# A change to a kernel

A Trainium2 kernel in raw Bass. Each change is traced through the code before it is run; then its result is given, and at the end why.

## The inputs

From the reference program:

~~~python
D_MODEL = 1024
BATCH = 1
SEQ = 512
DEPTH = 2
HEAD_DIM = 64
GRID_W = 64
MEM_LEN = 256
Q_BLOCK = 128
ROPE_THETA = 10000.0
EPS = 1e-6
NEG = -1e30
A_HEADS = 8
A_KV_HEADS = 2
B_HEADS = 8
B_KV_HEADS = 2
B_WINDOW = 128
C_HEADS = 8
C_Q_RANK = 256
C_KV_RANK = 128
C_NOPE = 64
C_ROPE = 32
C_V = 64
D_HEADS = 8
D_WIN_R = 8
D_WIN_C = 16
X_HEADS = 4
X_HEAD_DIM = 128
D_FF = -(-8 * D_MODEL // (3 * 256)) * 256
AB_SIZES = (A_HEADS * HEAD_DIM, A_KV_HEADS * HEAD_DIM, A_KV_HEADS * HEAD_DIM,
            B_HEADS * HEAD_DIM, B_KV_HEADS * HEAD_DIM, B_KV_HEADS * HEAD_DIM)
CD_SIZES = (C_Q_RANK, C_KV_RANK, C_ROPE,
            D_HEADS * HEAD_DIM, D_HEADS * HEAD_DIM, D_HEADS * HEAD_DIM)
IN_AB = sum(AB_SIZES)
IN_CD = sum(CD_SIZES)
MIX_AB = (A_HEADS + B_HEADS) * HEAD_DIM
MIX_CD = C_HEADS * C_V + D_HEADS * HEAD_DIM
DEPTH_2 = 1
N_BRANCH = 3
MIX_W = D_MODEL // 2
RWKV_HEAD = 64
RWKV_HEADS = MIX_W // RWKV_HEAD
RWKV_DECAY_RANK = 64
RWKV_A_RANK = 64
RWKV_G_RANK = 128
def setup_inputs(seed=0):
    out = dict(first_inputs(seed))
    for name, value in second_inputs(seed + 1).items():
        if name != "x":
            out[name + "_2"] = value
    return out
def setup_inputs(seed=0):
    import zlib
    import numpy as np
    out = dict(_drawn_inputs(seed))
    spreads = {}
    factors = {'g_mix': 2.736,
     'g_qa': 8.0,
     'g_ka': 8.0,
     'sink_b': 8.0,
     'g_cq': 8.0,
     'g_ckv': 5.859,
     'rpb_d': 4.681,
     'g_xq': 4.938,
     'g_mem': 3.441,
     'norm_mix_2': 3.113,
     'rw_w_up_2': 3.531,
     'rw_a0_2': 5.598,
     'rw_k_k_2': 64.0,
     'rw_k_a_2': 8.0,
     'rw_ln_w_2': 42.718,
     'rw_ln_b_2': 45.898,
     's5_a_re_2': 64.0,
     's5_a_im_2': 38.792,
     's5_b_re_2': 55.264,
     's5_b_im_2': 55.472,
     's5_c_re_2': 55.024,
     's5_c_im_2': 55.2,
     's5_log_step_2': 40.088,
     's5_b_glu_2': 64.0,
     'gla_norm_2': 7.718,
     'norm_mem_2': 8.0,
     'norm_xattn_2': 8.0,
     'norm_ffn_2': 17.846,
     'ffn_conv_b_2': 18.183,
     'norm_final_2': 7.995}
    for name, (base, spread) in spreads.items():
        noise = np.random.default_rng([zlib.crc32(name.encode()), seed]).standard_normal(out[name].shape)
        drawn = base * np.exp(spread * noise) if base else spread * noise
        out[name] = __import__('jax').numpy.asarray(drawn.astype(out[name].dtype))
    for name, factor in factors.items():
        out[name] = (out[name] * factor).astype(out[name].dtype)
    return out
~~~

## The kernel

This version passes the check below. Parts that the changes do not touch are left out, as marked.

~~~python
from contextlib import ExitStack
from dataclasses import dataclass
from typing import Any, Callable
import numpy as np
import concourse.bass as bass
from concourse import mybir
ALU = mybir.AluOpType
ACT = mybir.ActivationFunctionType
AX = mybir.AxisListType
F32 = mybir.dt.float32
P = 128
S = 512
D = 1024
DT = D // P
# ... lines 15 to 25 left out
RING = 5
def head_pairs(n, half):
    order = []
# ... lines 29 to 41 left out
MIX_ORDER = (0, 1, 2, 3, 4, 5, 6, 7, 8, 9, 12, 13, 10, 11)
# ... lines 43 to 67 left out
def put_cross(w, wq, wkv, wo, paired=False):
# ... lines 69 to 132 left out
    up = np.concatenate([a['gla_gk_up_2'][0], np.zeros((16, 256), np.float32)])
# ... lines 134 to 170 left out
    at, out = 0, {}
# ... lines 172 to 211 left out
    at, out = 0, {}
# ... lines 213 to 253 left out
    def up(self, n=1):
        self.total += n
        return self.sem, n
    def at(self, n):
        return self.sem, self.base + n
# ... lines 259 to 285 left out
        first = min(due, key=lambda d: (d[0], d[1]))
        first[0] = next(first[2], None)
        if first[0] is None:
            due.remove(first)
class S5Tables:
# ... lines 291 to 293 left out
        self.net, self.s = net, net.s
# ... lines 295 to 302 left out
        for dst, src in ((self.small[:, :], self.net.s5_small_d), (self.big[:, :, :], self.net.s5_big_d)):
# ... lines 304 to 321 left out
        for _ in range(8):
# ... lines 323 to 331 left out
        src = self.bb[:, j, :] if j < 2 else self.big[:, j - 2, :]
# ... lines 333 to 336 left out
        s, ps = self.s, self.net.ps
# ... lines 338 to 345 left out
    def dve(self, dve):
        s, n = self.s, 16
        two_pi = 2.0 * np.pi
        hi = 6.28125
        mid = float(np.float32(two_pi - hi) // 2.0 ** -20 * 2.0 ** -20)
        lo = float(two_pi - hi - mid)
        magic = 12582912.0
        ar, ai, _ = (self.small[:, n * j:n * (j + 1)] for j in range(3))
# ... lines 354 to 359 left out
        ts = lambda o, a, x, y, p, q: step(dve.tensor_scalar(o, a, x, y, p, q))
# ... lines 361 to 433 left out
        for k in range(self.LEVELS):
# ... lines 435 to 450 left out
            dve.tensor_tensor(pr, sq[:, 0, :], sq[:, 1, :], ALU.subtract).then_inc(*s['vec'].up())
# ... lines 452 to 473 left out
class Down:
    PAIRS = DT // 2
    def __init__(self, net, top, bottom, kb, gain=None, second=None, banks=None, heads=None, ready=None, ends=False, gained=None):
        p, tag, half = net.place, net.names, top.shape[1]
        net.names += 1
        self.net, self.s, self.top, self.bottom, self.gain, self.second = net, net.s, top, bottom, gain, second
# ... lines 480 to 485 stand in the diff
        self.xsq = p(f'd_xsq{tag}', [P, 2, S], kb[3])
        self.last_sums = p(f'd_last{tag}', [P, 4, S], kb[4]) if ends else None
        net.align(UNIT_BLOCKS)
        self.first = net.block_at // UNIT_BLOCKS
    def done(self, q, n):
        return (len(self.chunks) + 3) * q + len(self.chunks) - 1 + n
    def sums_of(self, g):
        if self.ends and g == len(self.chunks) * self.PAIRS - 1:
# ... lines 494 to 508 stand in the diff
            if n == 0:
                net.await_units(pe, self.first, 0)
            if n == 4 + 4 - 2 * last:
                pe.wait_ge(*self.s['headout'].at(len(self.heads) - 1))
            mm = pe.matmul(self.region(0, at), top[:, n * P:(n + 1) * P], x[:, k, lo], start=(k == 0), stop=False,
                           skip_group_check=True)
            if n == 0:
                net.unit_done(mm, self.first)
        self.filled = cuts[step + 1]
    def pe(self, pe, between=None, before_last=None):
        net, s, ts, sums, first, n_chunks = self.net, self.s, self.ts, self.sums, self.first, len(self.chunks)
        top_x, bottom_x = self.top, self.bottom
        lo, hi = slice(0, 256), slice(256, 512)
        for g in range(n_chunks * (self.PAIRS - self.ends)):
            q, c = divmod(g, n_chunks)
            top, bottom = net.pair_units(first, g)
            sw, ks = self.sums_of(g), range(self.chunks[c].start, self.chunks[c].stop)
# ... lines 526 to 532 left out
            ready = {5: 1, 6: 2, 4: 3, 7: 4}
            net.await_units(pe, first, g)
            if c == 0 and q >= 2:
                pe.wait_ge(*s['d_freed'].at(q - 1))
            elif c == 0 and self.banks:
# ... lines 538 to 544 stand in the diff
                if name in (3, 5, 6, 7) and not summed:
# ... lines 546 to 562 stand in the diff
                        net.unit_done(mm, first + 2 * g + 2)
                    elif g == 0 and n == 0 and j == 0:
                        net.unit_done(mm, first)
                    elif j == len(ks) - 1 and last and n in closes:
                        mm.then_inc(*s['w_p'].up(closes[n]))
                    elif j == len(ks) - 1 and n == 6:
# ... lines 569 to 571 left out
        net.block_at = (first + 2 * n_chunks * self.PAIRS) * UNIT_BLOCKS
        net.unit = first + 2 * n_chunks * self.PAIRS - 1
    LAST_AT = {1: (4, 0), 6: (4, 1), 7: (5, 0), 2: (6, 0), 4: (6, 1), 5: (1, 0), 3: (7, 0)}
    def last_region(self, name):
        bank, j = self.LAST_AT[name]
        return self.net.ps[:, bank, 256 * j:256 * j + 256]
    def last_pair_pe(self, pe, banks):
        net, s, ts, first, chunks = self.net, self.s, self.ts, self.first, self.chunks
        lo, hi, q, ones, ps = slice(0, 256), slice(256, 512), self.PAIRS - 1, net.c('ones'), net.ps
        base, ends = q * len(chunks), len(chunks) - 1
        block_of = lambda w, k: w[:, k * P:(k + 1) * P]
        def product(name, c, w, x, n=None):
            for j, k in enumerate(range(chunks[c].start, chunks[c].stop)):
                opens = c == 0 and j == 0 and name in (1, 2, 3, 5, 7)
                closes = k == chunks[-1].stop - 1
# ... lines 587 to 592 left out
        for c in range(len(chunks)):
            g = base + c
            top, bottom = net.pair_units(first, g)
# ... lines 596 to 617 left out
        net, s, u, v, done, q = self.net, self.s, self.u, self.v, self.done, self.PAIRS - 1
        lo, hi, m, at = slice(0, 256), slice(256, 512), 2 * self.PAIRS - 2, self.last_region
        def add(t, part, y, signal='vec'):
# ... lines 621 to 668 left out
        net = self.net
        dve.scalar_tensor_tensor(out=net.x[:, k, part], in0=net.x[:, k, part], scalar=gain(k), in1=net.root[:, part],
                                 op0=ALU.mult, op1=ALU.mult).then_inc(*self.s['prepared'].up())
    def last_pair_act(self, act, banks):
        net, s, m = self.net, self.s, DT - 2
        lo, hi = slice(0, 256), slice(256, 512)
# ... lines 675 to 683 left out
        act.wait_ge(*s['d_x'].at(n))
        square(m, lo)
        act.wait_ge(*s['d_x'].at(n + 1))
        square(m + 1, lo)
        root(0, lo)
        act.wait_ge(*s['d_x'].at(n + 2))
# ... lines 690 to 693 left out
    def weight_sums(self, dve, g):
        net, s, n_chunks = self.net, self.s, len(self.chunks)
        if 2 <= g < n_chunks * self.PAIRS - self.ends:
            q, c = divmod(g - 2, n_chunks)
            dve.wait_ge(*s['w_p'].at(self.done(q, 4) if c == n_chunks - 1 else self.done(q, 0) - (n_chunks - 2) + c))
        net.await_units(dve, self.first, g)
# ... lines 700 to 709 stand in the diff
        lo, hi = slice(0, 256), slice(256, 512)
        def squares(m):
# ... lines 712 to 721 left out
        def combine(q):
            m = 2 * q
            def add(t, part, y, last=False):
                xt = net.x[:, t, part]
                ins = dve.tensor_tensor(xt, xt, y, ALU.add)
                ins.then_inc(*(s['d_x'] if last else s['vec']).up())
            dve.wait_ge(*s['w_p'].at(done(q, 1)))
            dve.tensor_copy(u[:, :], region(q, 0)).then_inc(*s['vec'].up())
# ... lines 730 to 733 left out
            dve.tensor_tensor(u[:, :], u[:, :], region(q, 1), ALU.add).then_inc(*s['vec'].up())
            dve.wait_ge(*s['w_p'].at(done(q, 2)))
            dve.wait_ge(*s['vec'].now())
            dve.tensor_tensor(v[:, :], u[:, :], region(q, 2), ALU.add).then_inc(*s['vec'].up())
# ... lines 738 to 774 left out
    def act(self, act, between=None):
        net, s, gained = self.net, self.s, self.net.h if self.gained is None else self.gained
# ... lines 777 to 795 left out
        self.net, self.s, self.ps = net, net.s, net.ps
# ... lines 797 to 832 left out
        s, net = self.s, self.net
# ... lines 834 to 842 left out
        s, net = self.s, self.net
        steps, late, own = due
# ... lines 845 to 870 left out
        s, net = self.s, self.net
# ... lines 872 to 936 left out
        s, net = self.s, self.net
        u = self.units[p]
        top, bottom = net.ring[:, u % RING, :], net.ring[:, (u + 1) % RING, :]
# ... lines 940 to 957 left out
        s, ps, lo, hi = self.s, self.ps, slice(0, 256), slice(256, 512)
# ... lines 959 to 1013 left out
        self.net, self.s, self.base = net, net.s, net.s['v_out'].total
        self.early, self.late = ([(net.s['v_p'].at(n), *c) for n, *c in copies] for copies in (early, late))
    def act(self, act, copies):
        for wait, engine, dst, src in copies:
# ... lines 1018 to 1021 left out
        for wait, engine, dst, src in copies:
# ... lines 1023 to 1061 left out
class Net:
# ... lines 1063 to 1069 left out
        self.s.update((n, self.s[other]) for n, other in SHARED.items())
# ... lines 1071 to 1081 left out
        self.ps = ctx.enter_context(nc.psum_tensor('ps', [P, 8, S], F32))
# ... lines 1083 to 1118 left out
    def next_block(self, pe, n=1):
        u, j = divmod(self.block_at, UNIT_BLOCKS)
        if u != self.unit:
            pe.wait_ge(self.arrived[u % RING], 16 * (u // RING + 1))
            self.unit = u
        self.block_at += n
        return self.ring[:, u % RING, j * P:(j + n) * P]
    def release(self, mm):
        if self.s['used'].total < self.unit:
            mm.then_inc(*self.s['used'].up(self.unit - self.s['used'].total))
    unit = stage = 0 - 1
    def contract(self, pe, out, rhs, signal, deferred=False, ready='prepared'):
        for k, r in enumerate(rhs):
            if deferred:
                pe.wait_ge(*self.s[ready].at(k + 1))
            w = self.next_block(pe)
            mm = pe.matmul(out, w, r, start=(k == 0), stop=(k == len(rhs) - 1))
            if k == len(rhs) - 1:
# ... lines 1137 to 1142 stand in the diff
                pe.wait_ge(*self.s['prepared'].at(k + 1))
            w = self.next_block(pe)
            mm = pe.matmul(out, w, r, start=(k == 0), stop=(k == len(rhs) - 1))
            if k == len(rhs) - 1:
                mm.then_inc(*signal.up())
            else:
                self.release(mm)
            yield
    def group_steps(self, pe, bank, rhs, signal, deferred=False, ready='prepared'):
        for k, r in enumerate(rhs):
            if deferred:
                pe.wait_ge(*self.s[ready].at(k + 1))
# ... lines 1155 to 1158 left out
            if k == len(rhs) - 1:
                mm.then_inc(*signal.up())
# ... lines 1161 to 1164 left out
    def contract_tokens(self, pe, outs, lhs, n, signal, between=None):
        self.align(n)
        for k, tiles in enumerate(lhs):
# ... lines 1168 to 1170 left out
            for t, (out, l) in enumerate(zip(outs, tiles)):
                mm = pe.matmul(out, l, w, start=(k == 0), stop=(k == len(lhs) - 1))
                if k == len(lhs) - 1:
                    mm.then_inc(*signal.up())
# ... lines 1175 to 1193 left out
    def residual_pe(self, pe, m, src, part=None):
# ... lines 1195 to 1239 left out
    def cross_inputs(self, out, mem, mem_d, g_mem, g_x, k, v, q, groups):
        s, ps, p = self.s, self.ps, self.place
# ... lines 1242 to 1319 left out
        sums, ts = p(f'q_sums{tag}', [P, 2, 4, S], 0), p(f'x_sums{tag}', [P, 4, 4, 256], 108)
        u, v3, p1 = (p(f'{n}{tag}', [P, 256], 24 + j) for j, n in enumerate(('q_u2', 'q_u3', 'q_p1')))
        self.align(UNIT_BLOCKS)
        first, n_pairs, lo, hi = self.block_at // UNIT_BLOCKS - 2, nh // 2, slice(0, 256), slice(256, 512)
        k_read, v_read = s['k_out'].at(nh), s['v_out'].at(nh // 2)
        bank = lambda i: 4 * (i % 2)
# ... lines 1326 to 1367 left out
        def late_dve(dve, part):
# ... lines 1369 to 1371 left out
            dst = (q[:, nh - 1, lo], q[:, nh - 2, hi])[part]
            dve.tensor_tensor(dst, u[:, :], ps[:, b + 2 + part, 0:256], ALU.add).then_inc(*s['w_c'].up())
        return late_act, late_dve
    def open_scores(self, pe, groups, n):
        g, sets = len(groups[0].q), 4 // len(groups[0].q)
        for u in range(n):
            gr, qt = groups[u // 4], u % 4
            k0, k1 = gr.keys(qt)
            for i in range(len(gr.q[0])):
                for j in range(g):
# ... lines 1382 to 1388 stand in the diff
        n = len(units)
# ... lines 1390 to 1392 left out
        with ExitStack() as ctx:
# ... lines 1394 to 1521 left out
            def _(dve):
# ... lines 1523 to 1567 left out
                for i in range(n + 6):
# ... lines 1569 to 1579 left out
                    if weights and i == n:
                        weights(dve)
                    if p >= 0 and part == 3:
                        dve.wait_ge(*s['weighted'].at(p + 1))
# ... lines 1584 to 1589 stand in the diff
            def _(sync):
                if bias_heads:
                    sync.wait_ge(*evac.turned)
# ... lines 1593 to 1598 left out
    def pair_units(self, first, i):
        u = first + 2 * i
        return self.ring[:, u % RING, :], self.ring[:, (u + 1) % RING, :]
    def await_units(self, engine, first, i):
        for u in (first + 2 * i, first + 2 * i + 1):
            engine.wait_ge(self.arrived[u % RING], 16 * (u // RING + 1))
    def sum_weights(self, dve, top, bottom, out, n, signal):
        s, w = self.s, n * P
        a11, a12, a21, a22 = top[:, 0:w], top[:, 4 * P:4 * P + w], bottom[:, 0:w], bottom[:, 4 * P:4 * P + w]
        s1, s2, s3, s4 = (out[:, j, 0:w] for j in range(4))
        dve.tensor_tensor(s1, a21, a22, ALU.add).then_inc(*s['vec'].up())
        first = s['vec'].now()
        dve.tensor_tensor(s3, a11, a21, ALU.subtract).then_inc(*s['vec'].up())
        dve.wait_ge(*first)
# ... lines 1613 to 1627 stand in the diff
        bank = pair_bank(i) if bank is None else bank
        sw = sums[:, i % 2, :, :]
        lo, hi = slice(0, 256), slice(256, 512)
        a11, a12, a22 = (lambda k: half(top, k)), (lambda k: half(top, 4 + k)), (lambda k: half(bottom, 4 + k))
        sk = lambda j: (lambda k: half(sw[:, j, :], k))
        tk = lambda j: (lambda k: ts[:, j, k, :])
        self.await_units(pe, first, i + 1)
        if i >= 2:
            pe.wait_ge(*s['w_c11'].at(i - 1))
        p1, p6, p7, p5 = (0, a11, lambda k: h[:, k, lo], True), (1, sk(1), tk(1), True), (2, sk(2), tk(2), True), (3, sk(0), tk(0), True)
        p2, p4, p3 = (0, a12, lambda k: h[:, 4 + k, lo], False), (2, a22, tk(3), False), (3, sk(3), lambda k: h[:, 4 + k, hi], False)
        for n, product in enumerate((p1, p6, p7, p5, p2, p4, p3) if i else (p1, p2, p6, p7, p5, p4, p3)):
# ... lines 1640 to 1645 stand in the diff
                    pe.wait_ge(*hold)
            if i == 0 and product in (p6, p7, p5, p4):
                pe.wait_ge(*s['t_sum'].at({p6: 2, p7: 3, p5: 1, p4: 4}[product]))
            if n == 2 and i >= 2:
                pe.wait_ge(*s['w_c'].at(2 * i - 2))
            if product is p2:
                if i:
                    pe.wait_ge(*s['w_u'].at(3 * i + 1))
                else:
                    pe.wait_ge(*s['w_p1'].at(1))
            if product in (p4, p3):
                pe.wait_ge(*s['w_u'].at(3 * i + (2 if product is p4 else 3)))
            for k in range(4):
                if i == 0 and product in (p1, p2):
                    pe.wait_ge(*s['prepared'].at(k + (1 if product is p1 else 5)))
                mm = pe.matmul(ps[:, bank + at, 0:256], w(k), x(k), start=start and k == 0, stop=k == 3, skip_group_check=not start)
                if k == 3:
                    mm.then_inc(*s['w_p'].up())
                elif n == 6 and k == 1:
                    self.unit_done(mm, first + 2 * i + 4)
        self.block_at = (first + 2 * i + 4) * UNIT_BLOCKS
        self.unit = first + 2 * i + 3
    def two_steps(self, pe, i, unit, sums, ts, banks, hold=0):
        s, ps, h = self.s, self.ps, self.h
        top, bottom = self.ring[:, unit % RING, :], self.ring[:, (unit + 1) % RING, :]
        half = lambda w, k: w[:, k * P:(k + 1) * P]
        lo, hi = slice(0, 256), slice(256, 512)
# ... lines 1673 to 1682 left out
        for n, (bank, part, w, x) in enumerate((p1, p6, p7, p5, p2, p4, p3)):
# ... lines 1684 to 1705 left out
        top, bottom = self.ring[:, unit % RING, :], self.ring[:, (unit + 1) % RING, :]
# ... lines 1707 to 1724 left out
        s, ps = self.s, self.ps
# ... lines 1726 to 1735 left out
        s, ps, (a, b) = self.s, self.ps, banks
        lo, hi = slice(0, 256), slice(256, 512)
# ... lines 1738 to 1759 left out
        top, bottom = self.pair_units(first, i + 1)
        self.sum_weights(dve, top, bottom, sums[:, i % 2, :, :], 4, self.s['w_sum'])
    def combine_first(self, dve, i, p1, u, v, c22, bank=None):
        s, ps = self.s, self.ps
# ... lines 1764 to 1773 left out
    def copy_first(self, act, i, p1, bank=None):
# ... lines 1775 to 1779 left out
    def combine_last(self, dve, i, u, c21, c12, bank=None):
        s, ps = self.s, self.ps
# ... lines 1782 to 1786 left out
    def rhs_sums(self, dve, ts):
        s, h = self.s, self.h
        b11, b12, b21, b22 = h[:, 0:4, 0:256], h[:, 0:4, 256:512], h[:, 4:8, 0:256], h[:, 4:8, 256:512]
        t1, t2, t3, t4 = (ts[:, j, :, :] for j in range(4))
        made = s['t_sum'].total - s['t_sum'].base
        dve.tensor_tensor(t1, b12, b11, ALU.subtract).then_inc(*s['t_sum'].up())
        dve.wait_ge(*s['t_sum'].at(made + 1))
        dve.tensor_tensor(t2, b22, t1, ALU.subtract).then_inc(*s['t_sum'].up())
        dve.wait_ge(*s['t_sum'].at(made + 2))
        dve.tensor_tensor(t3, t2, b11, ALU.subtract).then_inc(*s['t_sum'].up())
        dve.tensor_tensor(t4, b21, t2, ALU.subtract).then_inc(*s['t_sum'].up())
    def residual_fill(self, src):
        def fill(pe, step):
# ... lines 1800 to 1804 left out
    def plain_pe(self, pe, src, hg):
        for m in range(DT):
            self.residual_pe(pe, m, src, 1 if m < 4 else None)
        self.align(UNIT_BLOCKS)
        pe.wait_ge(*self.s['x_add'].at(5))
        for k in range(DT):
            pe.wait_ge(*self.s['x_g'].at(k + 1))
            mm = pe.matmul(self.ps[:, 0, :], self.next_block(pe), hg[:, k, :], start=(k == 0), stop=(k == DT - 1))
            if k == DT - 1:
                mm.then_inc(*self.s['projected'].up())
            else:
                self.release(mm)
# ... lines 1817 to 1824 stand in the diff
            self.residual_act(act, m, xsq)
            act.activation(hg[:, m, :], self.x[:, m, :], ACT.Copy, scale=gain(m)).then_inc(*self.s['x_g'].up())
        self.root_act(act, 2)
    def plain_dve(self, dve, gain, xsq, ms, w, first, sums, ts):
# ... lines 1829 to 1838 left out
        self.down = make([[s['w_c11'].at(n + j), s['w_c'].at(2 * (n + j))] for j in range(2)])
# ... lines 1840 to 1842 left out
    def gated(self, src, gain, hid, down, beside=None):
        s, ps, p = self.s, self.ps, self.place
        tag = self.names
        self.names += 1
        sums, ts = p(f'w_sums{tag}', [P, 2, 4, S], 44), p(f'h_sums{tag}', [P, 4, 4, 256], 60)
        u, v, c12, c21, c22 = (p(f'{n}{tag}', [P, 256], 76 + j) for j, n in enumerate(('u2', 'u3', 'c12_', 'c21_', 'c22_')))
        sg, p1 = self.sumsq, p(f'p1_{tag}', [P, 256], 42)
        hg, xsq = p(f'x_gained{tag}', [P, DT, S], 12), p(f'g_xsq{tag}', [P, 2, S], 100)
        ms, w = p(f'g_mean{tag}', [P, S], 104), p(f'g_w{tag}', [P, S], 106)
        first = self.ffn_unit(src)
# ... lines 1853 to 1863 stand in the diff
                        beside.direct_products(pe)
            @block.scalar
            def _(act):
                other = beside.act(act) if beside else iter(())
                self.plain_act(act, xsq, gain, hg)
# ... lines 1869 to 1882 left out
            def _(dve):
                self.plain_dve(dve, gain, xsq, ms, w, first, sums, ts)
                dve.wait_ge(*s['projected'].at(1))
                dve.tensor_tensor(sg[:, :], ps[:, 0, :], self.root[:, :], ALU.mult).then_inc(*s['prescaled'].up())
                dve.wait_ge(*s['projected'].at(2))
# ... lines 1888 to 1917 left out
    def tiles(self, buf, n=None, first=0):
        return [buf[:, i, :] for i in range(first, n or buf.shape[1])]
    def heads_opening(self, q, k, v, groups):
        s, ps, p = self.s, self.ps, self.place
        rope, raw, sq = p('rope_ab', [P, 4, S], 70), p('raw_ab', [P, 3, S], 40), p('sq_ab', [P, 2, S], 46)
        rs, ms, w = p('rs_ab', [P, 2, S], 50), p('ms_ab', [P, 2, S], 54), p('w_ab', [P, S], 58)
        nrm, t1, t2 = p('nrm_ab', [P, 3, S], 60), p('t1_ab', [P, S], 66), p('t2_ab', [P, S], 68)
        hg, xsq = p('x_gained_ab', [P, DT, S], 78), p('xsq_ab', [P, 2, S], 94)
        x_ms, x_w, swapped = p('x_mean_ab', [P, S], 98), p('x_w_ab', [P, S], 100), p('swapped_ab', [P, 3, S], 102)
        tiles = [(self.v('g_qa'), 0, q[:, i, :]) for i in range(4)] + [(self.v('g_ka'), 0, k[:, 0, :])]
        tiles += [(None, 2, q[:, 4 + i, :]) for i in range(4)] + [(None, 2, k[:, 1, :])]
        n, heads, opening = len(tiles), 5, 2
# ... lines 1930 to 1940 left out
        evac = Evacuation(self, [], [(4 if t == 3 else 2 + t // 2 * 2, ('act', 'dve')[t // 2], v[:, t, :], v_half(t)) for t in range(4)])
# ... lines 1942 to 1953 left out
                        self.contract(pe, ps[:, m % 2, :], self.tiles(hg), s['projected'], deferred=m == 0, ready='x_g')
# ... lines 1955 to 2033 left out
                    dve.tensor_tensor(raw[:, m % 3, :], ps[:, m % 2, :], self.root[:, :], ALU.mult).then_inc(*s['opened'].up())
# ... lines 2035 to 2073 left out
    def mixer_ab(self):
# ... lines 2075 to 2083 left out
                             [[(6, 64 * j, 64)] for j in range(2)], [(6, o[:, 4 * m + i, :])], 64 ** -0.5, **kw)
        groups = ([group(0, i, keys=lambda qt: (0, 4)) for i in range(4)]
# ... lines 2086 to 2092 stand in the diff
        q, k, v = p('q_c', [P, 8, S], 0), p('k_c', [P, 8, S], 48), p('v_c', [P, 4, S], 40)
        qd, kd, vd = p('q_d', [P, 4, S], 16), p('k_d', [P, 4, S], 24), p('v_d', [P, 4, S], 32)
        rows = [slice(0, 64), slice(64, 128)]
        out = [q[:, 2 * i, :] for i in range(4)] + self.tiles(qd)
# ... lines 2097 to 2099 left out
        groups = ([group([q[:, 2 * i + j, :] for j in range(2)], [k[:, 2 * i + j, :] for j in range(2)], v, i, 96 ** -0.5)
                        for i in range(4)]
                       + [group([qd[r, i, :] for r in rows], [kd[r, i, :] for r in rows], vd, 4 + i, 64 ** -0.5,
# ... lines 2103 to 2109 stand in the diff
        low, kr = p('low_c', [P, 3, S], 64), p('kr_c', [P, S], 70)
        h, swapped, k_swapped = p('h_c', [P, DT, S], 95), p('swapped_c', [P, 3, S], 111), p('kr_swapped', [P, S], 86)
        t1, t2, sq = p('t1_c', [P, S], 117), p('t2_c', [P, S], 119), p('sq_c', [P, 3, S], 121)
        rope = p('rope_c', [P, 2, S], 132)
        ms, w, c_rs, c_ms = (p(n, [P, S], kb) for n, kb in (('l_mean', 72), ('l_w', 74), ('c_root', 76), ('c_mean', 78)))
        k_rs, k_ms, kraw = (p(n, [P, S], kb) for n, kb in (('k_root', 80), ('k_mean', 82), ('kr_raw', 84)))
        kparts = p('kr_parts', [P, S], 88)
        low_t, hg, hn = self.tiles(low), self.tiles(self.h), self.tiles(h)
# ... lines 2118 to 2121 left out
        evac = Evacuation(self, vd_out[:2], vd_out[2:])
        evac.turned = s['c_mix'].at(8)
        with stage as block:
# ... lines 2125 to 2231 left out
            def _(dve):
# ... lines 2233 to 2261 left out
                def finish(i):
# ... lines 2263 to 2266 left out
                    dve.tensor_tensor(t2[turned, :], swapped[turned, i % 3, :], rope[turned, 1, :], ALU.mult).then_inc(*s['vec'].up())
                    dve.wait_ge(*s['vec'].now())
                    dve.tensor_tensor(q[turned, i, :], t1[turned, :], t2[turned, :], ALU.add).then_inc(*s['c_mix'].up())
# ... lines 2270 to 2284 left out
    def cross(self, out, mem_d, g_mem, g_x, heads_n, dv):
# ... lines 2286 to 2290 left out
        groups = [HeadGroup([[q[:, w * h + i, :] for i in range(w)]], [[k[:, w * h + i, :] for i in range(w)]],
                                  lambda b, j, h=h: [v[:, b, P * (w * h + i):P * (w * h + i + 1)] for i in range(w)],
                                  [[(6 + i, 0, P) for i in range(w)]], [(6 + i, o[:, w * h + i, :]) for i in range(w)],
                                  dv ** -0.5, keys=lambda qt: (0, 2), folded=True) for h in range(heads_n)]
        late = self.cross_inputs(out, mem, mem_d, g_mem, g_x, k, v, q, groups)
        if nh == 4:
            self.attention(groups, 92, 4, None, self.residual_fill(self.tiles(o)), late=late)
# ... lines 2298 to 2304 stand in the diff
        src = self.mixer_ab()
        both, square = self.place('gain_both', [P, DT], 95), self.place('gain_square', [P, DT], 95.125)
        gains = [(lambda k: self.v('g_mix', DT + k),), (lambda k: both[:, k:k + 1], lambda k: square[:, k:k + 1])]
        for i in range(2):
            o = self.cross(src, self.mem_d, lambda k: self.v('g_mem', DT * i + k), lambda k: self.v('g_xq', DT * i + k), 4, P)
            hid = self.place(f'hid{i}', [P, FT, S], 0)
            self.gated(self.tiles(o), lambda k: self.v('g_ffn', DT * i + k), hid,
# ... lines 2312 to 2316 left out
    def rwkv_gates(self, at):
        s, ps = self.s, self.ps
# ... lines 2319 to 2330 left out
        def act_(act, low, sw, a):
            yield at
            for ready in self.low_mixed:
                act.wait_ge(*ready)
# ... lines 2335 to 2345 left out
        s, ps = self.s, self.ps
# ... lines 2347 to 2371 left out
        def blocks(bank, lhs, rhs, signal, across=0):
# ... lines 2373 to 2458 left out
        s, ps = self.s, self.ps
# ... lines 2460 to 3110 left out
    def gla_dve(self, dve, qk, zm, ab, cum, ep, en, pc, att, st, y, sq, ms, w, go):
# ... lines 3112 to 3142 left out
        for c in range(NC):
# ... lines 3144 to 3153 left out
            for j in range(2):
                yc = y[:, j::2, c * CH:(c + 1) * CH]
                ins = dve.tensor_tensor(yc, yc, ps[:, 1 + j, 0:P].rearrange("p (i t) -> p i t", i=2), ALU.add)
# ... lines 3157 to 3190 left out
                def shifted():
                    self.align(UNIT_BLOCKS)
                    self.shift_units = []
                    for i in range(pairs):
                        if i == 0:
                            pe.wait_ge(*self.v_read[1])
                            pe.wait_ge(*self.h_summed)
                        if i == 1:
                            pe.wait_ge(*self.s5_shaped)
                            for j in range(4):
                                if j >= 2:
                                    pe.wait_ge(*s['s5_glu'].at(j - 1))
                                self.contract(pe, ps[:, 2 + j % 2, :], self.tiles(u), s['s5_out'])
                            yield begin(1)
                            pe.wait_ge(*s['g_kt'].at(2))
                        if i >= 2:
                            pe.wait_ge(*s['w_c11'].at(i - 1))
                            pe.wait_ge(*s['w_c'].at(2 * i - 2))
                        self.shift_units.append(self.block_at // UNIT_BLOCKS)
                        for k, _ in enumerate(self.two_steps(pe, i, self.shift_units[i], sums, t_of, banks(i))):
                            yield begin(i) + 0.865 * k
# ... lines 3212 to 3214 left out
                def shifted():
                    for i in range(pairs):
                        if i:
                            yield begin(i) + 3.5
                            self.two_act(act, i, p1[:, :], None, banks(i), 0)
                        yield begin(i) + 8.7
                        self.two_act(act, i, None, pr[:, slot(2 * i), lo], banks(i), 1, s['mixed'].at(2 * i - 2) if i >= 2 else None)
# ... lines 3222 to 3235 left out
                def shifted():
                    dve.wait_ge(*s['pool'].at(1))
                    for part in range(2):
                        self.two_sums(dve, 0, self.shift_units[0], sums, part)
                    for i in range(pairs):
                        a, b = slot(2 * i), slot(2 * i + 1)
                        combine = lambda part: self.two_dve(dve, i, p1[:, :], u2[:, :], u3[:, :], pr[:, a, hi], pr[:, b, lo],
                                                            pr[:, b, hi], banks(i), part)
                        yield begin(i) + 3.9
                        combine(0)
                        yield begin(i) + 7
                        combine(1)
                        if 0 < i < pairs - 1:
                            yield begin(i) + 7.3
                            self.two_sums(dve, i + 1, self.shift_units[i + 1], sums, 0)
                        yield begin(i) + 12.2
                        combine(2)
                        if 0 < i < pairs - 1:
                            self.two_sums(dve, i + 1, self.shift_units[i + 1], sums, 1)
                        yield max(begin(i) + 13, 16)
                        dve.wait_ge(*s['w_c11'].at(i + 1))
                        dve.wait_ge(*s['w_c'].at(2 * i + 2))
                        dve.wait_ge(*s['w_u'].at(3 * i + 3))
                        for n in (2 * i, 2 * i + 1):
                            dve.tensor_tensor(df[:, n % 2, :], pr[:, slot(n), 0:S], pr[:, slot(n), 1:S + 1],
                                              ALU.subtract).then_inc(*s['vec'].up())
                            dve.wait_ge(*s['vec'].now())
                            dve.scalar_tensor_tensor(out=dst[n], in0=df[:, n % 2, :], scalar=self.v('mu', MIX_ORDER[n]),
                                                     in1=pr[:, slot(n), 1:S + 1], op0=ALU.mult, op1=ALU.add).then_inc(*s['mixed'].up())
                        if i == 0:
                            yield 21
                            for part in range(2):
                                self.two_sums(dve, 1, self.shift_units[1], sums, part)
# ... lines 3269 to 3289 left out
    def conv_gated(self, paired, gain, hid, down):
        s, ps, p = self.s, self.ps, self.place
        sums, ts = p('c_sums', [P, 2, 4, S], 44), p('c_h_sums', [P, 4, 4, 256], 60)
# ... lines 3293 to 3295 left out
        hg, ms, w = paired.gained, p('c_mean', [P, S], 104), p('c_w', [P, S], 106)
# ... lines 3297 to 3313 left out
        with self.phase() as block:
            @block.tensor
            def _(pe):
                pe.wait_ge(*freed[2])
                for k in range(DT):
                    pe.wait_ge(*gained[k if k < DT - 2 else DT - 1])
                    mm = pe.matmul(ps[:, 0, :], self.next_block(pe), hg[:, k, :], start=(k == 0), stop=(k == DT - 1))
                    if k == DT - 1:
                        mm.then_inc(*s['projected'].up())
                    else:
                        self.release(mm)
# ... lines 3325 to 3336 stand in the diff
                    t = FT * j + f
                    if f >= 2:
# ... lines 3339 to 3368 left out
            def _(dve):
# ... lines 3370 to 3374 left out
                for j in range(2):
                    dve.wait_ge(*s['projected'].at(j + 1))
                    dve.tensor_tensor(xs[:, 0, j, :], ps[:, j, :], self.root[:, :], ALU.mult).then_inc(*s['copied'].up())
                def shifted(f):
                    dve.wait_ge(*s['scaled'].at(2 * f + 2))
                    if f == 0:
                        dve.wait_ge(*s['copied'].at(2))
                    else:
                        dve.wait_ge(*s['w_c11'].at(f))
                        dve.wait_ge(*s['w_c'].at(2 * f))
                    for lag in (1, 2):
                        for j in range(2):
                            out = cv[:, f % 2, j, lag:S]
                            ins = dve.scalar_tensor_tensor(out=out, in0=xs[:, f % 2, j, 0:S - lag],
                                                           scalar=self.v('conv', (2 - lag) * 2 * FT + FT * j + f), in1=out,
                                                           op0=ALU.mult, op1=ALU.add)
                            ins.then_inc(*s['vec' if lag == 1 else ('conv_gate', 'conv_up')[j]].up())
                        if lag == 1:
                            dve.wait_ge(*s['vec'].now())
                def finish(f):
                    dve.wait_ge(*s['gated'].at(f + 1))
                    dve.wait_ge(*s['conv_up'].at(f + 1))
# ... lines 3397 to 3404 stand in the diff
                        opened = self.open_down(dve, down)
# ... lines 3406 to 3408 left out
                    if i == FT - 2:
                        opened.rhs_sums(dve, 0)
# ... lines 3411 to 3416 left out
    def second_block(self, down, both, square):
# ... lines 3418 to 3426 left out
        paired = self.cross(self.down, self.mem2_d, lambda k: self.v('norm_mem', k), lambda k: self.v('norm_xattn', k), 4, 2 * P)
# ... lines 3428 to 3481 left out
~~~

## The check

Each version is built for the chip and then run in the instruction-level simulator with its race detector on. The run must end, and the outputs must be finite and agree with the reference within bounds. A version can fail by a data race, a semaphore race, a deadlock, NaN or inf, wrong values, a read of memory that it has not written, or a refusal by the build. The simulator fills memory that was never written with NaN and refuses most reads of bytes that still belong to an earlier tile.

## Change 1, to the kernel above

~~~diff
--- before.py
+++ after.py
@@ -480,6 +480,7 @@
         self.banks, self.heads, self.ready = banks, heads, ready
         self.w_ahead, self.t_ahead = 1 if banks or heads or ready else 0, 1 if banks else 0
         self.filled, self.ends, self.x_ready, self.gained = 0, ends, None, gained
+        self.far = bool(heads) and len(heads[-1].dst) == 2
         self.chunks = [slice(k, min(k + 4, half)) for k in range(0, half, 4)]
         self.ts, self.sums = p(f'hid_sums{tag}', [P, 3, half, 256], kb[0]), p(f'd_sums{tag}', [P, 2, 4, S], kb[1])
         self.u, self.v = p(f'd_u2{tag}', [P, 256], kb[2]), p(f'd_u3{tag}', [P, 256], kb[2] + 1)
@@ -494,15 +495,25 @@
             return self.last_sums
         return self.sums[:, (g + 1) % 2, :, :]
     def order(self, q, c):
+        if self.heads and q == 0:
+            return 1, 5, 2, 3, 6, 4, 7
         if c == 0 and (q == 0 or len(self.chunks) > 1):
             return 1, 2, 3, 5, 6, 4, 7
         return 1, 6, 5, 7, 2, 4, 3
     def region(self, q, j):
+        if self.far and q == 1 and j == 0:
+            return self.net.ps[:, 3, 256:512]
         return self.net.ps[:, 4 * (q % 2) + j // 2, 256 * (j % 2):256 * (j % 2) + 256]
     def fill(self, pe, step):
         net, lo, last = self.net, slice(0, 256), len(self.heads[-1].dst)
         cuts = (0, 0, 4, 7) if last == 1 else (0, 2, 4, 6)
         top, _ = net.pair_units(self.first, 0)
+        if step == 2 and self.far:
+            net.await_units(pe, self.first, 1)
+            ahead, _ = net.pair_units(self.first, 1)
+            for k in range(4):
+                pe.matmul(self.region(1, 0), ahead[:, k * P:(k + 1) * P], self.top[:, k, lo], start=(k == 0), stop=False,
+                          skip_group_check=True)
         for n in range(cuts[step], cuts[step + 1]):
             half, k = divmod(n, 4)
             at, x = ((0, self.top), (4, self.bottom))[half]
@@ -538,7 +549,7 @@
                 for read in self.banks[q]:
                     pe.wait_ge(*read)
             order, last = self.order(q, c), c == n_chunks - 1
-            closes = {4: 1, 6: 3} if order[1] == 2 else {1: 1, 3: 1, 5: 1, 6: 1}
+            closes = {4: 1, 6: 3} if order[4] == 6 else {1: 1, 3: 1, 5: 1, 6: 1}
             summed = False
             for n, name in enumerate(order):
                 at, w, x = products[name]
@@ -546,17 +557,21 @@
                     pe.wait_ge(*s['w_sum'].at(g + 1 - self.w_ahead))
                     summed = True
                 if q == 0 and name in ready:
-                    pe.wait_ge(*s['t_sum'].at(4 * (c - self.t_ahead) + ready[name]))
+                    pe.wait_ge(*s['t_sum'].at(4 * (c - self.t_ahead) + ready[name] - (1 if self.heads else 0)))
                 if name == 3 and before_last:
                     before_last(q)
                 if self.heads and g == 0 and name == 2:
                     pe.wait_ge(*net.last_head[1])
+                if self.far and q == 2 and name == 3:
+                    pe.wait_ge(*s['d_x'].at(2))
                 for j, k in enumerate(ks):
-                    if g == 0 and 4 * n + j < self.filled:
+                    if g == 0 and name in (1, 2) and 4 * (name - 1) + j < self.filled:
+                        continue
+                    if self.far and q == 1 and name == 1:
                         continue
                     if self.ready and g == 0 and name in (1, 2):
                         pe.wait_ge(*self.ready[k if name == 1 else 4 + k])
-                    opens = c == 0 and j == 0 and name in (1, 2, 3, 5)
+                    opens = c == 0 and j == 0 and (name in (1, 2, 3, 5) or self.far and q == 1 and name == 6)
                     mm = pe.matmul(self.region(q, at), w(j), x(k), start=opens, stop=last and j == len(ks) - 1,
                                    skip_group_check=True)
                     if n == 6 and j == 1:
@@ -700,10 +715,13 @@
         top, bottom = net.pair_units(self.first, g)
         c = self.chunks[g % n_chunks]
         net.sum_weights(dve, top, bottom, self.sums_of(g), c.stop - c.start, s['w_sum'])
+    def first_difference(self, dve):
+        lo, hi = slice(0, 256), slice(256, 512)
+        dve.tensor_tensor(self.top[:, :, hi], self.top[:, :, hi], self.top[:, :, lo], ALU.subtract).then_inc(*self.s['t_sum'].up())
     def rhs_sums(self, dve, c):
         k, x, y, ts, lo, hi = self.chunks[c], self.top, self.bottom, self.ts, slice(0, 256), slice(256, 512)
         self.net.sum_rhs(dve, [x[:, k, lo], x[:, k, hi], y[:, k, lo], y[:, k, hi]],
-                         [x[:, k, hi], ts[:, 0, k, :], ts[:, 1, k, :], ts[:, 2, k, :]], self.s['t_sum'])
+                         [x[:, k, hi], ts[:, 0, k, :], ts[:, 1, k, :], ts[:, 2, k, :]], self.s['t_sum'], bool(self.heads))
     def dve(self, dve, between=None):
         net, s, n_chunks = self.net, self.s, len(self.chunks)
         u, v, xsq, region, done = self.u, self.v, self.xsq, self.region, self.done
@@ -1137,6 +1155,14 @@
                 mm.then_inc(*signal.up())
             else:
                 self.release(mm)
+    def contract_part(self, pe, out, rhs, signal, ks):
+        for k in ks:
+            w = self.next_block(pe)
+            mm = pe.matmul(out, w, rhs[k], start=(k == 0), stop=(k == len(rhs) - 1))
+            if k == len(rhs) - 1:
+                mm.then_inc(*signal.up())
+            else:
+                self.release(mm)
     def contract_steps(self, pe, out, rhs, signal, deferred=False):
         for k, r in enumerate(rhs):
             if deferred:
@@ -1382,7 +1408,7 @@
                     mm = pe.matmul(self.ps[:, (u % sets) * g + j, 0:(k1 - k0) * P], gr.q[j][i][:, qt * P:(qt + 1) * P],
                                    gr.k[j][i][:, k0 * P:k1 * P], start=(i == 0), stop=(i == len(gr.q[0]) - 1))
             mm.then_inc(*self.s['scored'].up())
-    def attention(self, groups, kb, opened, evac, fill=None, weights=None, late=None):
+    def attention(self, groups, kb, opened, evac, fill=None, weights=None, late=None, parted=None):
         s, ps = self.s, self.ps
         g, sets = len(groups[0].q), 4 // len(groups[0].q)
         units = [(p, qt) for p in range(len(groups)) for qt in range(4)]
@@ -1584,6 +1610,9 @@
                         for at, dst in groups[p].dst:
                             ins = dve.tensor_copy(dst, ps[:, at, :])
                         ins.then_inc(*s['headout'].up())
+                        if parted and p == len(groups) - 2:
+                            dve.wait_ge(*s['headout'].at(p + 1))
+                            parted(dve)
                 self.last_head = len(groups[-1].dst), s['headout'].at(len(groups))
                 self.mem_free = self.last_head[1]
             @block.sync
@@ -1613,15 +1642,15 @@
         dve.tensor_tensor(s2, s1, a11, ALU.subtract).then_inc(*s['vec'].up())
         dve.wait_ge(*s['vec'].now())
         dve.tensor_tensor(s4, a12, s2, ALU.subtract).then_inc(*signal.up())
-    def sum_rhs(self, dve, b, t, signals):
+    def sum_rhs(self, dve, b, t, signals, opened=False):
         s = self.s
         b11, b12, b21, b22 = b
         t1, t2, t3, t4 = t
-        for out, x, y in ((t1, b12, b11), (t2, b22, t1), (t4, b21, t2), (t3, t2, b11)):
+        for out, x, y in ((t1, b12, b11), (t2, b22, t1), (t4, b21, t2), (t3, t2, b11))[int(opened):]:
             if out is not t1 and out is not t3:
                 dve.wait_ge(*signals.now())
             dve.tensor_tensor(out, x, y, ALU.subtract).then_inc(*signals.up())
-    def products_up(self, pe, i, first, sums, ts, h, hold=None, bank=None, middle=None):
+    def products_up(self, pe, i, first, sums, ts, h, hold=None, bank=None, middle=None, between=None):
         s, ps = self.s, self.ps
         top, bottom = self.pair_units(first, i + 1)
         half = lambda w, k: w[:, k * P:(k + 1) * P]
@@ -1640,6 +1669,8 @@
             at, w, x, start = product
             if middle and n == 4:
                 middle()
+            if between and n == 1:
+                between()
             if n == 1:
                 pe.wait_ge(*s['w_sum'].at(i + 1))
                 if hold:
@@ -1817,8 +1848,9 @@
             if k == 3:
                 self.root_pe(pe, 2)
         pe.wait_ge(*self.s['x_add'].at(6))
-        self.contract(pe, self.ps[:, 1, :], self.tiles(hg), self.s['projected'])
+        self.contract_part(pe, self.ps[:, 1, :], self.tiles(hg), self.s['projected'], range(DT - 2))
         pe.wait_ge(*self.s['x_add'].at(DT))
+        return lambda: self.contract_part(pe, self.ps[:, 1, :], self.tiles(hg), self.s['projected'], range(DT - 2, DT))
     def plain_act(self, act, xsq, gain, hg):
         act.preload_act_table_set('natural_log_exp_and_others')
         for m in range(DT):
@@ -1853,11 +1885,12 @@
         with self.phase() as block:
             @block.tensor
             def _(pe):
-                self.plain_pe(pe, src, hg)
+                rest = self.plain_pe(pe, src, hg)
                 for i in range(FT - 1):
                     if i == 1:
                         pe.wait_ge(*s['freed'].at(1))
-                    self.products_up(pe, i, first, sums, ts, self.h, s['s5_bt'].at(i - 13) if beside and 14 <= i <= 18 else None)
+                    self.products_up(pe, i, first, sums, ts, self.h, s['s5_bt'].at(i - 13) if beside and 14 <= i <= 18 else None,
+                                     between=None if i else rest)
                     if beside and 12 <= i < 16:
                         beside.transposed(pe, i - 12)
                     if beside and i == 16:
@@ -2086,7 +2119,7 @@
                    + [group(1, i, keys=near, mask=band, sink=self.vec[:, c + 2 * i:c + 2 * i + 2]) for i in range(4)])
         evac = self.heads_opening(q, k, v, groups)
         down = Down(self, o[:, 0:4, :], o[:, 4:8, :], (24, 0, 36, 100), heads=groups)
-        self.attention(groups, 24, 2, evac, down.fill, lambda dve: down.weight_sums(dve, 0))
+        self.attention(groups, 24, 2, evac, down.fill, lambda dve: down.weight_sums(dve, 0), parted=down.first_difference)
         return down
     def mixer_cd(self, down):
         p = self.place
@@ -2103,7 +2136,7 @@
                                 bias=(2 * i, 2 * i + 1)) for i in range(4)])
         evac = self.latent_inputs(down, q, k, v, qd, kd, vd, groups)
         out = Down(self, q[:, 0:8:2, :], qd[:, :, :], (24, 110, 36, 100), heads=groups)
-        self.attention(groups, 64, 2, evac, out.fill, lambda dve: out.weight_sums(dve, 0))
+        self.attention(groups, 64, 2, evac, out.fill, lambda dve: out.weight_sums(dve, 0), parted=out.first_difference)
         return out
     def latent_inputs(self, down, q, k, v, qd, kd, vd, groups):
         s, ps, p = self.s, self.ps, self.place
@@ -2298,7 +2331,7 @@
             return o
         paired = Down(self, o[:, 0:4, :], o[:, 4:8, :], (60, 44, 76, 100), lambda m: self.v('norm_ffn', m), heads=groups,
                       gained=p('c_gained', [P, DT, S], 12))
-        self.attention(groups, 124, 4, None, paired.fill, lambda dve: paired.weight_sums(dve, 0), late=late)
+        self.attention(groups, 124, 4, None, paired.fill, lambda dve: paired.weight_sums(dve, 0), late, paired.first_difference)
         return paired
     def first_block(self):
         self.s5_tables = S5Tables(self)
@@ -3325,12 +3358,13 @@
                     if k == 4:
                         pe.wait_ge(*squared)
                         pe.matmul(ps[:, 2, :], self.c('ones'), self.sumsq[:, :], start=True, stop=True).then_inc(*s['x_sum'].up())
-                self.contract(pe, ps[:, 1, :], self.tiles(hg), s['projected'])
+                self.contract_part(pe, ps[:, 1, :], self.tiles(hg), s['projected'], range(DT - 2))
                 pe.wait_ge(*freed[3])
+                rest = lambda: self.contract_part(pe, ps[:, 1, :], self.tiles(hg), s['projected'], range(DT - 2, DT))
                 for i in range(FT - 1):
                     if i == 1:
                         pe.wait_ge(*s['copied'].at(2))
-                    self.products_up(pe, i, first, sums, ts, self.h)
+                    self.products_up(pe, i, first, sums, ts, self.h, between=None if i else rest)
             @block.scalar
             def _(act):
                 def scaled(f, j):
@@ -3397,8 +3431,11 @@
                     dve.tensor_tensor(hid[:, f, :], cv[:, f % 2, 1, :], sg[:, f % 2, :], ALU.mult).then_inc(*s['mixed'].up())
                 for i in range(FT - 1):
                     f = i + 1
-                    shifted(i)
+                    if i:
+                        shifted(i)
                     self.combine_first(dve, i, p1[:, :], u[:, :], v[:, :], xs[:, f % 2, 1, hi])
+                    if i == 0:
+                        shifted(0)
                     if i < FT - 2:
                         self.sums_up(dve, i + 1, first, sums)
                     else:
~~~

### Trace

1. Hunks in order.
- `Down.__init__` adds `far`, true when the last head's `dst` has two entries.
- `order` gives 1,5,2,3,6,4,7 to q 0 with heads.
- `region(1, 0)` moves to bank 3 columns 256:512 when far.
- `fill` step 2 adds four matmuls there from pair 1.
- `closes` now tests `order[4] == 6`.
- The `t_sum` counts drop by one with heads. The skip test is by name. Far skips name 1 at q 1, lets name 6 open there, and waits on `d_x.at(2)` before name 3 at q 2.
- `first_difference` writes `top[:, :, hi]` and increments `t_sum`. `rhs_sums` and `sum_rhs` skip t1.
- `contract_part` is new. `attention` gains `parted`. `products_up` gains `between`.
- `plain_pe` and `conv_gated` hold back the last two blocks of `projected` 2 until after p1 of pair 0.
- `conv_gated` moves `shifted(0)` behind `combine_first(0)`.

2. Which Down is far? `mixer_ab` has `[(6, o[:, 4 * m + i, :])]`, one entry, so it is not far. The `mixer_cd` entry is left out. The paired cross has w = 2 and `(6 + i, ...)`, two entries, so it is far. All three have `half` = 4, one chunk, so g = q, and the `PAIRS` count is 4.

3. Does the new order keep the `w_p` meaning? The old q 0 order 1,2,3,5,6,4,7 increments at n = 4 with names {1,2,3,5,6} done, and by 3 at n = 6. The new order has the same five names at n = 4 and 7 last. `order[4]` is 6 in both opening orders and 2 in 1,6,5,7,2,4,3, so the `closes` choice is unchanged for every case.

4. Do the written bits survive the new order? By `region`, index j lies in bank j//2. The openers 1, 2, 3 and 5 still each come before the names that do not open: 6 after 1, 4 after 2, 7 after 5. The name-to-index table is left out, but the relative order of those pairs is the same as in the old order.

5. Skip by name: `4 * (name - 1) + j < self.filled`. With `filled` = 7 (cuts 0,0,4,7), name 1 skips j 0..3 and name 2 skips j 0..2, leaving j 3. With 6 it leaves j 2 and 3. Both match what `fill` wrote, where n 0..3 is region 0 and n 4.. is region 4. Without heads `filled` is 0 and nothing is skipped.

6. `t_sum`. `first_difference` increments once in the attention phase. `w_ahead` = 1 for heads shows that counts made in attention fall below the base of the next phase, as for `w_sum`. Then t2, t4, t3 give 1, 2, 3, and `ready` minus one gives 6→1, 4→2, 7→3, 5→0. The value 5→0 is the base, which already includes t1. In `sum_rhs` the first remaining output is t2, which does `dve.wait_ge(*signals.now())`, so it waits for t1. Whether `SHARED` aliases `t_sum` with a semaphore of attention is left out.

7. Is `top` complete at `first_difference`? It runs at p = len-2 after `headout.at(p + 1)`. For ab this is group 6, while top tiles are groups 0..3; for the paired cross it is head 2, while top is heads 0 and 1. Only the hi halves are written in place; `fill` reads only `x[:, k, lo]`. The old t1 had the same in-place target. Equal input and output with the same pattern is exact overlap, and all operands share a start partition.

8. P5 now runs before the wait on `net.last_head[1]`. It reads t1 and the sums, both waited for. P2 and then P3, which read bottom, come after that wait. Its bank held scores; the printed fill already writes banks 0 and 2 in attention, so the score reads are behind PE by its last steps. The exact waits are left out.

9. Far fill into bank 3. The cross has g = 1 and sets = 4, so unit 15 scores into bank 3. Is it read by step 2? With g = 2, as in the cd groups, the last unit occupies banks 2 and 3, and step 2 of the passing fill writes bank 2 there. If the loop times fill by step alone, unit 15 has been read by then in the cross too. The loop is left out. The operands are safe: `top[:, 0..3, lo]` is already read by steps 0 and 1, and pair 1 gets its own `await_units`. Units first+2 and first+3 need only units first-3 and first-2 free, and `unit_done(mm, self.first)` at n = 0 released those. No cycle forms.

10. Does q 0's P3 start in bank 3 harm the finished P1? The Trainium skill's PSUM page states that a `first_mm` matmul clears bits over the bank and not data. All four matmuls of the ahead product are done by then, nothing accumulates there again, and q 1 skips name 1. Name 6 at q 1 must then open bank 4, and it does, being the first writer there.

11. Bank 3 between DVE's `tensor_copy(u[:, :], region(q, 0))` at q 1 and PE's P3 of q 2 in bank 3 lo. The PSUM page makes that a collision by bank and quadrant. `d_freed.at(1)` covers combine(0) only, so the ordering rests on `d_x.at(2)`. `add` increments `d_x` only with `last`. If that is once per combine, 2 is reached only in combine(1) and the copy is behind it. If it is twice, once per tile, 2 is reached by combine(0) and the copy is unordered. The `last=True` calls are left out. With the second count the wait would add little beyond `d_freed.at(1)`, which speaks weakly for the first. This one stays open. At q 3, region (3, 0) is back in bank 4 and is opened by P1.

12. `rest`. Blocks 0..5 of bank 1 run, then p1 of pair 0, then blocks 6 and 7. `next_block` continues from `block_at`, which `products_up` changes only at its end. `start` falls on k = 0 and `stop` on k = 7. The waits `freed.at(1)` and `copied.at(2)` guard i = 1, so pair 0 lies outside banks 0 and 1 and p1 cannot clear bank 1's bits.

13. Deadlock through `rest`? p1 waits for `prepared`, made in `plain_dve` before DVE waits on `projected`. `rest` comes before `w_sum` and before p2's `w_p1` wait, so `projected` 2 needs nothing later.

14. `shifted(0)` after `combine_first(0)`. The latter writes `xs[:, 1, 1, hi]`; the former reads `xs[:, 0]`, so there is no overlap. A cycle would need ScalarE to wait for `conv_gate` of f = 0 before `copy_first(0)`, since p2 needs `w_p1`. That ScalarE order is left out; nothing printed shows such a wait.

15. Weighing. Counts, orders, operands and ring use all close. The riskiest new access is the DVE read of bank 3 hi at q 1 against P3 of q 2, held by `pe.wait_ge(*s['d_x'].at(2))`. Next come unit 15's bank in `fill` and the moved `shifted(0)`. No printed line proves a fault, so a pass is forecast, with a bank race as the main alternative.

Verdict before the run: it passes the check (chance of passing: 64 in 100).

### Result

The version failed with a data race.

~~~text
RaceCondition: Single-core race (core 0)
READ(o_ab_67) without proper synchronization with prior op WRITE(o_ab_67) which is DVE instruction #306, but this READ is only synchronized with DVE instructions through #305.
Prior Instruction I-1674 : DVE TensorCopy wait:S[weighted]>=8 out=[dt.float32@o_ab_67_set+3584:[[4096, 128], [1, 512]]] in=[dt.float32@ps_set+3072:[[4096, 128], [1, 512]]]  update:S[headout]++1
Current Instruction I-1950 : DVE TensorTensor wait:S[t_sum]>=1 out=[dt.float32@hid_sums0_600_set:[[3072, 128], [1, 1024]]] in=[dt.float32@o_ab_67_set+2304:[[4096, 128], [512, 4], [1, 256]], dt.float32@o_ab_67_set+256:[[4096, 128], [512, 4], [1, 256]]] op=AluOpType.subtract  update:S[t_sum]++1
~~~

## Trying a fix

The current instruction I-1950 is t2 = b22 - t1: offset 2304 is 4 * 512 + 256, the high halves of `o_ab_67` tiles 4 to 7, and offset 256 is t1. The prior instruction I-1674 is the last head's `tensor_copy` at 3584 = 7 * 512, tile 7, DVE #306. Before the change t1 was issued after that copy, so `dve.wait_ge(*signals.now())` covered the copy too. `parted(dve)` now makes t1 before the copy, as #305, and the `[int(opened):]` loop begins with t2, whose `t_sum` >= 1 reaches only #305. DVE queue order is no data fence. A repair must supply completion of the last `headout` before t2. `rhs_sums` serves all three Downs with heads; t4 follows t2, so one wait there covers its bottom read too.

~~~diff
--- before.py
+++ after.py
@@ -721,4 +721,6 @@
     def rhs_sums(self, dve, c):
         k, x, y, ts, lo, hi = self.chunks[c], self.top, self.bottom, self.ts, slice(0, 256), slice(256, 512)
+        if self.heads:
+            dve.wait_ge(*self.net.last_head[1])
         self.net.sum_rhs(dve, [x[:, k, lo], x[:, k, hi], y[:, k, lo], y[:, k, hi]],
                          [x[:, k, hi], ts[:, 0, k, :], ts[:, 1, k, :], ts[:, 2, k, :]], self.s['t_sum'], bool(self.heads))
~~~

`net.last_head[1]` is the final `headout` count, raised by the prior instruction itself, and PE already waits on the same pair in `Down.pe`. The copy precedes the wait in DVE's order, so no cycle arises and no count moves. The early t1 stays. The remaining risk is a fault hidden so far, mainly the far Down's bank 3 guard `d_x.at(2)`, whose increments rest on left-out calls, or the moved `shifted(0)`. A pass is more likely than not. Chance of passing: 73 in 100.

The patched version passed the check.

The pass confirms that waiting for the last `headout` before t2 removes the race; it was not run on a chip. The patch cures the fault and adds no surplus order, since t2 reads through tile 7. The early t1 and the rest of the change stay. That t1 is "#305" is likely, as the message names no instruction for that number. The new waits and moves elsewhere, among them `d_x.at(2)`, were not tested alone.

## Why change 1 failed

The deciding rule is that DVE program order does not order a read after a write: a wait must reach the writer, or an explicit drain must stand between. It is in the message, and the Trainium skill's VectorE page agrees that DRAIN does not make a same-engine read-after-write safe. Before the change these lines were protected without saying so, because waiting for a later DVE instruction's increment also covered the earlier copy.

Chip harm is unsettled: that page measured stale data between consecutive ops and none after one intervening op, and what DVE runs between the two is not printed.

The trace in hindsight. Step 6 was incomplete. Its finding "so it waits for t1" holds, but it checked only that t2's t1 operand was ready and not its other operand, `b22`. Step 7 then checked only `top` ("top tiles are groups 0..3") and asked nothing about `bottom`, whose last tile group 7 writes after `first_difference`.

The printed code shows it: the loop tuple `(t2, b22, t1)`, `y[:, k, hi]` as `b22`, `parted` at `len(groups) - 2`, and no `headout` wait in `rhs_sums`. The call of `rhs_sums` in `Down.dve` is left out; that no wait before it covers the copy is known from the message. Step 8 even noted that PE needs `net.last_head[1]` before reading bottom, without asking the same of DVE. Step 15's claim that orders and operands "all close" falls with this, and its list of the riskiest places left this read out.

The places left open in steps 9, 11 and 14 (unit 15's bank, `d_x.at(2)`, the moved `shifted(0)`) stand unchanged in the patched version, and the check raised nothing there.

To carry over. When an instruction is moved earlier on its engine, list the writes that waits on its semaphore used to cover by coming later. Then check every operand of its dependents, not only the moved result, against the writes now issued after it.
